# A change to a kernel

A Trainium2 kernel in raw Bass. Each change is traced through the code before it is run; then its result is given, and at the end why.

## The inputs

From the reference program:

~~~python
D_MODEL = 2048
BATCH = 1
SEQ = 256
DEPTH = 2
EPS = 1e-6
NEG_INF = -1e30
HEAD_DIM_A = 64
N_Q_HEADS_A = (D_MODEL // 2) // HEAD_DIM_A
N_KV_HEADS_A = N_Q_HEADS_A // 8
Q_PER_KV_A = N_Q_HEADS_A // N_KV_HEADS_A
WIDTH_A = N_Q_HEADS_A * HEAD_DIM_A
KV_WIDTH_A = N_KV_HEADS_A * HEAD_DIM_A
WINDOW = 128
CHUNK_B = 128
WIDTH_B = D_MODEL // 2
N_GROUPS_B = 8
GROUP_B = WIDTH_B // N_GROUPS_B
HEAD_K_C = 128
HEAD_V_C = 128
WIDTH_C = D_MODEL // 2
N_HEADS_C = WIDTH_C // HEAD_V_C
KEY_WIDTH_C = N_HEADS_C * HEAD_K_C
WIDTH_D = D_MODEL // 2
N_HEADS_D = 4
KEY_WIDTH_D = WIDTH_D // 2
HEAD_K_D = KEY_WIDTH_D // N_HEADS_D
HEAD_V_D = WIDTH_D // N_HEADS_D
GATE_RANK_D = 16
GATE_LOGIT_NORM_D = 16.0
LA_CHUNK = 64
PLE_DIM = 256
N_EVEN = (DEPTH + 1) // 2
N_ODD = DEPTH // 2
EVEN_SPLITS = (WIDTH_A, KV_WIDTH_A, KV_WIDTH_A, WIDTH_A, WIDTH_B, WIDTH_B, WIDTH_B)
IN_EVEN = sum(EVEN_SPLITS)
IN_ODD = sum(ODD_SPLITS)
MIX_EVEN = WIDTH_A + WIDTH_B
MIX_ODD = WIDTH_C + WIDTH_D
def setup_inputs(seed: int = 0) -> dict:
    key = jax.random.key(seed)
    ks = jax.random.split(key, 24)
    f32 = jnp.float32
    nrm = lambda k, shape, scale: jax.random.normal(k, shape, f32) * scale
    gain = lambda k, shape: 1.0 + 0.02 * jax.random.normal(k, shape, f32)
    return {
        'x': nrm(ks[0], (BATCH, SEQ, D_MODEL), 1.0),
        'p': nrm(ks[1], (DEPTH, BATCH, SEQ, PLE_DIM), 1.0),
        'norm_mix': gain(ks[2], (DEPTH, D_MODEL)),
        'w_in_even': nrm(ks[3], (N_EVEN, D_MODEL, IN_EVEN), D_MODEL ** -0.5),
        'sinks_a': nrm(ks[4], (N_EVEN, N_Q_HEADS_A), 0.5),
        'vnorm_b': gain(ks[5], (N_EVEN, WIDTH_B)),
        'w_spatial_b': nrm(ks[6], (N_EVEN, N_GROUPS_B, CHUNK_B, CHUNK_B), CHUNK_B ** -0.5),
        'b_spatial_b': 1.0 + nrm(ks[7], (N_EVEN, N_GROUPS_B, CHUNK_B), 0.02),
        'w_out_even': nrm(ks[8], (N_EVEN, MIX_EVEN, D_MODEL), MIX_EVEN ** -0.5),
        'w_in_odd': nrm(ks[9], (N_ODD, D_MODEL, IN_ODD), D_MODEL ** -0.5),
        'lower_bounds_c': nrm(ks[10], (DEPTH, KEY_WIDTH_C), 0.5),
        'onorm_c': gain(ks[11], (N_ODD, WIDTH_C)),
        'w_gate_up_d': nrm(ks[12], (N_ODD, GATE_RANK_D, KEY_WIDTH_D), GATE_RANK_D ** -0.5),
        'b_gate_d': nrm(ks[13], (N_ODD, KEY_WIDTH_D), 0.1),
        'onorm_d': gain(ks[14], (N_ODD, WIDTH_D)),
        'w_out_odd': nrm(ks[15], (N_ODD, MIX_ODD, D_MODEL), MIX_ODD ** -0.5),
        'w_ple_proj': nrm(ks[16], (DEPTH, PLE_DIM, D_MODEL), PLE_DIM ** -0.5),
        'ple_norm': gain(ks[17], (DEPTH, D_MODEL)),
        'ple_gate_norm': gain(ks[18], (DEPTH, D_MODEL)),
        'w_ple_gate': nrm(ks[19], (DEPTH, D_MODEL, D_MODEL), D_MODEL ** -0.5),
        'final_norm': gain(ks[20], (D_MODEL,)),
    }
def setup_inputs(seed=0):
    import zlib
    import numpy as np
    out = dict(_drawn_inputs(seed))
    spreads = {}
    factors = {'norm_mix': 2.688,
     'sinks_a': 35.23,
     'vnorm_b': 28.745,
     'b_spatial_b': 8.0,
     'onorm_c': 200.0,
     'b_gate_d': 4.55,
     'onorm_d': 200.0,
     'ple_norm': 93.127,
     'ple_gate_norm': 64.0,
     'final_norm': 23.783}
    for name, (base, spread) in spreads.items():
        noise = np.random.default_rng([zlib.crc32(name.encode()), seed]).standard_normal(out[name].shape)
        drawn = base * np.exp(spread * noise) if base else spread * noise
        out[name] = __import__('jax').numpy.asarray(drawn.astype(out[name].dtype))
    for name, factor in factors.items():
        out[name] = (out[name] * factor).astype(out[name].dtype)
    return out
~~~

## The kernel

This version passes the check below. Parts that the changes do not touch are left out, as marked.

~~~python
from contextlib import ExitStack
import concourse.bass as bass
from concourse import mybir
P = 128
F32 = mybir.dt.float32
F32R = mybir.dt.float32r
I32 = mybir.dt.int32
ALU = mybir.AluOpType
ACT = mybir.ActivationFunctionType
AX = mybir.AxisListType
EPS = 1e-6
NEG_INF = -1e30
D_MODEL = 2048
SEQ = 256
TILES = SEQ // P
KT = D_MODEL // P
COLS = 512
K_PER_SLOT = 2
SLOTS = KT // K_PER_SLOT
RING = 4
CHUNKS = D_MODEL // COLS
PLE = 256
HEADS_A, KV_A, HD_A = 16, 2, 64
GROUPS_B = 8
WIDTH_B = D_MODEL // 2
LEVELS = (128, 64, 32, 16, 8, 4, 2, 1)
SCALE_LA = float(P) ** -0.5
LN_LEAST = 2.0 ** -63
EVEN_IN = [(1024, 256), (0, 512), (512, 512)] + [(1280 + 512 * i, 512) for i in range(8)]
# ... lines 30 to 35 left out
C_MIX, C_GATE, C_ONORM = 0, 2 * KT, 4 * KT
C_BSP = C_ONORM + KT
C_LB = C_BSP + GROUPS_B
C_BG = C_LB + 16
N_ROWS = C_BG + 4
PLAN = ([("in0", i) for i in range(len(EVEN_IN))] + [("e0", i) for i in range(CHUNKS)]
        + [("out0", i) for i in range(CHUNKS)] + [("gate0", i) for i in range(CHUNKS)]
        + [("in1", i) for i in range(len(ODD_IN))]
        + [("e1", i) for i in range(CHUNKS)] + [("out1", i) for i in range(CHUNKS)]
        + [("gate1", i) for i in range(CHUNKS)])
NUMBER = {c: n for n, c in enumerate(PLAN)}
def slots_of(c):
    return 1 if c[0] in ("e0", "e1") else SLOTS
# ... lines 49 to 55 stand in the diff
M0_USES = ([f"S{u}" for u in range(len(UNITS))]
           + [f"A{n}{a}" for n in range(GROUPS_LA) for a in ["d0", "d1", *range(len(LEVELS))]] + [f"AV{i}" for i in (1, 3, 5, 7)])
M1_USES = [f"O{u}" for u in range(len(UNITS))] + [f"mix{i}" for i in range(4)] + ["up0", "up1"] + [f"AV{i}" for i in (0, 2, 4, 6)]
T_NO, M0_NO, M1_NO = ({u: i for i, u in enumerate(x)} for x in (T_USES, M0_USES, M1_USES))
SPLITS = {**{f"x{c}": (0, 4 * c, C_MIX + 4 * c) for c in range(CHUNKS)}, "p0": ("p", 0, None),
          "ya0": (1, 0, None), "ya1": (1, 4, None), "yb0": (1, 8, None), "yb1": (1, 12, None),
          **{f"out0{c}": (0, 4 * c, C_GATE + 4 * c) for c in range(CHUNKS)},
          **{f"gate0{c}": (1, 4 * c, C_MIX + KT + 4 * c) for c in range(CHUNKS)},
          "p1": ("p", 0, None), **{f"yo{c}": (0, 4 * c, C_ONORM + 4 * c) for c in range(CHUNKS)},
          **{f"out1{c}": (1, 4 * c, C_GATE + KT + 4 * c) for c in range(CHUNKS)}}
SPLIT_NO = {u: i for i, u in enumerate(["x0", "x1", "x2"] + [u for u in T_USES[1:] if u in SPLITS])}
STATS = [("X", 2, D_MODEL), ("V", 4, WIDTH_B), ("E0", 8, D_MODEL), ("H0", 8, D_MODEL), ("H1", 8, D_MODEL),
         ("E1", 8, D_MODEL), ("H2", 8, D_MODEL), ("H3", 8, D_MODEL)]
# ... lines 69 to 75 stand in the diff
    return SLOTS * (O_F[n] + 1) + 1
def av_place(i):
    return AT_AV + SLOTS * (i // 2) + 2 * (i % 2)
def av_heads(i):
    c = i // 2
    return (4, P, 4 * c) if c < 2 else (2, 2 * P, 8 + 2 * (c - 2))
def trunk(nc, x, p, norm_mix, w_in_even, sinks_a, vnorm_b, w_spatial_b, b_spatial_b, w_out_even,
          w_in_odd, lower_bounds_c, onorm_c, w_gate_up_d, b_gate_d, onorm_d, w_out_odd,
          w_ple_proj, ple_norm, ple_gate_norm, w_ple_gate, final_norm, out):
    with ExitStack() as ctx:
        def sb(name, shape, dt=F32):
            return ctx.enter_context(nc.sbuf_tensor(name, shape, dt))
        def sem(name):
            return ctx.enter_context(nc.semaphore(name))
        raw = sb("raw", [P, RING, K_PER_SLOT * COLS])
        whi = sb("whi", [P, RING, K_PER_SLOT * COLS], F32R)
        wlo = sb("wlo", [P, RING, K_PER_SLOT * COLS], F32R)
        h = sb("h", [P, TILES, D_MODEL])
# ... lines 94 to 98 left out
        ident = sb("ident", [P, P])
        ones = sb("ones", [P, P])
        cols = sb("cols", [P, N_ROWS])
# ... lines 102 to 127 left out
        rows = work[0:N_ROWS, 7680:7680 + P]
        level_buf = [flat(e)[:, 1024 * i:1024 * (i + 1)] for i in range(4)]
        wsp = part(11776, GROUPS_B, P)
# ... lines 131 to 140 left out
        O = part(11776, TILES, D_MODEL)
        pin1 = part(0, TILES, PLE)
        sgate = [part(5120 + 1024 * i, TILES, COLS) for i in range(2)]
        gbc = work[:, 13824:15872]
        ms = small[:, 0:64].rearrange("p (r t c) -> p r t c", r=8, t=2)
# ... lines 146 to 151 left out
        nmax, dsink, esink, psumr, rinv = (heads_of(136 + 32 * i, HEADS_A) for i in range(5))
        oms, ovar, orstd = (heads_of(296 + 24 * i, 12) for i in range(3))
        lb_max, lb_a, lb_b, lb_sum, lb, omlb = (small[:, 368 + 8 * i:376 + 8 * i] for i in range(6))
        acc = [[ctx.enter_context(nc.psum_tensor(f"acc{a}{t}", [P, COLS], F32)) for t in range(2)] for a in range(2)]
        T = [ctx.enter_context(nc.psum_tensor(f"T{i}", [P, COLS], F32)) for i in range(2)]
        M0 = ctx.enter_context(nc.psum_tensor("M0", [P, COLS], F32))
        M1 = ctx.enter_context(nc.psum_tensor("M1", [P, COLS], F32))
# ... lines 159 to 165 stand in the diff
            sem(n) for n in ("rows_in", "wsp_in", "p_in", "sink_in", "vgain_in", "up_in", "gain_in", "stored"))
        small_zero, ident_made, masks_made, kpad_zero, scores_zero = (
            sem(n) for n in ("small_zero", "ident_made", "masks_made", "kpad_zero", "scores_zero"))
        cols_full, cols_made, spatial_masked, lb_shifted, lb_exps = (
            sem(n) for n in ("cols_full", "cols_made", "spatial_masked", "lb_shifted", "lb_exps"))
        squares, mean_made, rstd_made = sem("squares"), sem("mean_made"), sem("rstd_made")
        kpad_made, scores_shifted, probs_made, ga_made, y_gated, v_normed = (
            sem(n) for n in ("kpad_made", "scores_shifted", "probs_made", "ga_made", "y_gated", "v_normed"))
        sig_made, f_made, ln_made, abs_made, lv_sub, lv_exp, lv_mul, o_squares, o_rstd = (
            sem(n) for n in ("sig_made", "f_made", "ln_made", "abs_made", "lv_sub", "lv_exp", "lv_mul",
                             "o_squares", "o_rstd"))
        e_scaled, h_gated, h_gained = sem("e_scaled"), sem("h_gated"), sem("h_gained")
        normed = [sem("normed0"), sem("normed1")]
        dve_step, act_step, pool_step = sem("dve_step"), sem("act_step"), sem("pool_step")
        def source(c, s):
# ... lines 181 to 189 left out
            r0 = s * K_PER_SLOT * P
            return w[r0:r0 + K_PER_SLOT * P, c0:c0 + n].rearrange("(k p) n -> p k n", p=P)
        def slot_view(ring, c, s):
            n = EVEN_IN[c[1]][1] if c[0] == "in0" else ODD_IN[c[1]][1] if c[0] == "in1" else COLS
            r = (FIRST_SLOT[c] + s) % RING
            return ring[:, r, 0:K_PER_SLOT * n].rearrange("p (k n) -> p k n", n=n)
# ... lines 196 to 199 left out
        def wait_use(eng, s, table, name):
            eng.wait_ge(s, table[name] + 1)
        def wait_rstd(eng, name):
            eng.wait_ge(rstd_made, STAT_NO[name] + 1)
        banks = {"x1": (M0, M1), "x2": acc[1]}
        def av_bank(i):
            return (M1, m1_full, m1_read, M1_NO) if i % 2 == 0 else (M0, m0_full, m0_read, M0_NO)
        def level_views(a, m):
            return a.rearrange("p (b z m) -> p b z m", z=2, m=m)
# ... lines 209 to 230 stand in the diff
            sp.dma_start(vgain, vnorm_b[0].partition_broadcast(P)).then_inc(vgain_in, 16)
            weights(PLAN[0], RING)
            for c in PLAN[1:]:
                weights(c)
                if c == ("out0", 0):
                    wait_use(sp, m1_read, M1_NO, "mix3")
                    sp.dma_start(gbc, ple_norm[0].partition_broadcast(P)).then_inc(gain_in, 16)
                    sp.dma_start(upw[:], w_gate_up_d[0]).then_inc(up_in, 16)
                    wait_use(sp, t_full, T_NO, "ya1")
                    sp.dma_start(pin1, p[1, 0].rearrange("(t p) d -> p t d", p=P)).then_inc(p_in, 16)
                if c == ("out1", 0):
                    wait_use(sp, t_full, T_NO, "yo3")
                    sp.dma_start(gbc, ple_norm[1].partition_broadcast(P)).then_inc(gain_in, 16)
                if c == ("gate1", 0):
                    sp.wait_ge(e_scaled, 2 * CHUNKS)
                    sp.dma_start(gbc, final_norm.partition_broadcast(P)).then_inc(gain_in, 16)
            for half in range(2):
                for t in range(TILES):
                    sp.wait_ge(normed[t], half + 1)
                    cs = slice(half * 1024, (half + 1) * 1024)
                    sp.dma_start(out[0, t * P:(t + 1) * P, cs], e[:, t, cs]).then_inc(stored, 16)
            sp.wait_ge(stored, 16 * 2 * TILES)
        @block.tensor
        def _(pe):
            def take_T(name):
                if T_NO[name]:
                    pe.wait_ge(t_read, T_NO[name])
            def turn(name, src):
                B = banks.get(name, T)
                if B is T:
                    take_T(name)
                for k in range(4):
                    for t in range(TILES):
# ... lines 264 to 269 stand in the diff
                for k in range(PLE // P):
                    for t in range(TILES):
                        last = nc.tensor.transpose(T[0][:, k * SEQ + t * P:k * SEQ + (t + 1) * P],
                                                   src[:, t, k * P:(k + 1) * P], ident[:])
                last.then_inc(t_full, 1)
            def slot(c, s, hi, lo):
# ... lines 276 to 279 left out
                for k in range(k_n):
                    first, final = s == 0 and k == 0, s == slots_of(c) - 1 and k == k_n - 1
                    for t in range(TILES):
                        o = acc[NUMBER[c] % 2][t][:, 0:w]
                        xh, xl = (b[:, K_PER_SLOT * s + k, t * P:(t + 1) * P] for b in (hi, lo))
                        nc.tensor.matmul(o, xh, wl[:, k, :], start=first, stop=False)
                        nc.tensor.matmul(o, xl, wh[:, k, :], start=False, stop=False)
                        last = nc.tensor.matmul(o, xh, wh[:, k, :], start=False, stop=final)
                last.then_inc(slot_used, 1)
            def chunk(c, buf, late=None, between=lambda s: None):
                if NUMBER[c] >= 2:
                    wait_read(pe, PLAN[NUMBER[c] - 2])
# ... lines 292 to 297 stand in the diff
                wait_use(pe, t_read, T_NO, f"p{layer}")
                for i in range(CHUNKS):
                    wait_read(pe, PLAN[NUMBER[(f"e{layer}", i)] - 2])
                    slot((f"e{layer}", i), 0, phi, plo)
            def scores(u):
                b, heads = UNITS[u]
                if u == 0:
                    wait_use(pe, t_read, T_NO, "q1")
# ... lines 306 to 312 left out
            def turn_probs(u):
                pe.wait_ge(probs_made, u + 1)
                take_T(f"P{u}")
                for i in range(4):
                    last = nc.tensor.transpose(T[0][:, i * P:(i + 1) * P], Pm[:, u % 2, i * P:(i + 1) * P], ident[:])
                last.then_inc(t_full, 1)
            def values(u):
                b, heads = UNITS[u]
                wait_use(pe, t_read, T_NO, f"P{u}")
                if u:
                    wait_use(pe, m1_read, M1_NO, f"O{u - 1}")
                for i, hd in enumerate(heads):
                    v0 = P + (hd // 8) * HD_A
                    for j in range(b + 1):
                        q = (i * (b + 1) + j) * P
                        last = nc.tensor.matmul(M1[:, i * HD_A:(i + 1) * HD_A], PT[:, u % 2, q:q + P],
                                                kv[:, j, v0:v0 + HD_A], start=(j == 0), stop=(j == b))
                last.then_inc(m1_full, 1)
            def mix(i):
                t, half = i // 2, i % 2
                pe.wait_ge(m1_read, M1_NO[f"mix{i}"])
                for g in range(4 * half, 4 * half + 4):
                    last = nc.tensor.matmul(M1[:, (g % 4) * P:(g % 4 + 1) * P], wT[:, g, :],
                                            v_b[:, t, g * P:(g + 1) * P], start=True, stop=True)
# ... lines 337 to 342 stand in the diff
                    pe.wait_ge(wsp_in, 16)
                    take_T("wsp")
                    for g in range(GROUPS_B):
                        last = nc.tensor.transpose(T[g // 4][:, (g % 4) * P:(g % 4 + 1) * P], wsp[:, g, :], ident[:])
                    last.then_inc(t_full, 1)
                if at == AT_K:
                    pe.wait_ge(kpad_made, 1)
                    take_T("k")
                    for g in range(KV_A):
                        for z in range(2):
                            for t in range(TILES):
                                last = nc.tensor.transpose(T[g][:, z * SEQ + t * P:z * SEQ + (t + 1) * P],
                                                           kpad[:, t, g, z, :], ident[:])
                    last.then_inc(t_full, 1)
                for c in range(2):
                    if at == AT_Q + SLOTS * c:
                        wait_read(pe, ("in0", E_Q + c))
                        turn(f"q{c}", qo[:, :, c * COLS:(c + 1) * COLS])
                for u in range(len(UNITS)):
# ... lines 362 to 371 left out
                for m in range(4):
                    if at == AT_MIX + m:
                        if m == 0:
                            pe.wait_ge(v_normed, TILES)
# ... lines 376 to 380 left out
            def level(n, i):
                m, X = LEVELS[i], level_buf[i % 4]
# ... lines 383 to 419 left out
            def odd(i, s):
                at = SLOTS * i + s
                if at == 2:
                    pe.wait_ge(h_gated, CHUNKS)
# ... lines 424 to 426 left out
                for n in range(GROUPS_LA):
                    b = group_start(n)
                    if at == b + G_F:
                        wait_read(pe, ("in1", O_F[n]))
                        turn(f"f{n}", zf)
                        if n == 2:
                            pe.wait_ge(up_in, 16)
# ... lines 434 to 448 left out
                if at == AT_GLR:
                    wait_read(pe, ("in1", O_GLR))
                    take_T("glr")
                    for t in range(TILES):
                        last = nc.tensor.transpose(T[0][0:GLR, t * P:(t + 1) * P], glr[:, t, :], ident[:])
                    last.then_inc(t_full, 1)
# ... lines 455 to 457 left out
                for c in range(2):
                    if at == AT_YO + SLOTS * c:
                        turn_o(c)
            def turn_out(layer, c):
                wait_read(pe, (f"out{layer}", c))
                turn(f"out{layer}{c}", h[:, :, c * COLS:(c + 1) * COLS])
            def turn_gate(c):
# ... lines 465 to 476 stand in the diff
            pe.wait_ge(y_gated, 4)
            turn("yb1", u_b[:, :, COLS:2 * COLS])
            for c in range(CHUNKS):
                chunk(("out0", c), 1, late=None if c else "yb1",
                      between=lambda s: turn_out(0, c - 1) if c and s == 2 else None)
            for c in range(CHUNKS):
# ... lines 483 to 490 left out
            for c in range(CHUNKS):
                chunk(("out1", c), 0, late=None if c else "yo3",
                      between=lambda s: turn_out(1, c - 1) if c and s == 2 else turn_o(3) if c == 0 and s == 3 else None)
            for c in range(CHUNKS):
# ... lines 495 to 497 left out
        def _(act):
            steps = [0]
            sq_n, o_sq_n = [0], [0]
            def link(ins):
                steps[0] += 1
                ins.then_inc(act_step, 1)
                act.wait_ge(act_step, steps[0])
            def split_w(c, s):
                n = FIRST_SLOT[c] + s
                act.wait_ge(landed[n % RING], 16 * (n // RING + 1))
                if n >= RING:
                    act.wait_ge(slot_used, n - RING + 1)
                nc.scalar.activation(slot_view(whi, c, s), slot_view(raw, c, s), ACT.Copy).then_inc(hi_made, 1)
            def split_T(name):
                buf, k0, gain = SPLITS[name]
                B = banks.get(name, T)
                if B is T:
                    wait_use(act, t_full, T_NO, name)
                else:
                    act.wait_ge(x_turned, ["x1", "x2"].index(name) + 1)
                if gain is None:
                    hi = phi if buf == "p" else bhi[buf]
                    for i in range(1 if buf == "p" else 2):
                        last = nc.scalar.activation(hi[:, k0 + 2 * i:k0 + 2 * i + 2, :].rearrange("p a b -> p (a b)"),
                                                    T[i][:], ACT.Copy)
                else:
                    if gain == C_MIX:
                        act.wait_ge(cols_made, 1)
                    for k in range(4):
                        last = nc.scalar.activation(bhi[buf][:, k0 + k, :], B[k // 2][:, (k % 2) * SEQ:(k % 2 + 1) * SEQ],
                                                    ACT.Copy, scale=cols[:, gain + k:gain + k + 1])
                last.then_inc(t_hi, 1)
            def square(src, dst):
                if sq_n[0]:
                    act.wait_ge(squares, sq_n[0])
# ... lines 533 to 535 left out
                nc.scalar.activation(junk[:, 0:src.shape[-1]], src, ACT.Square, accum_out=dst).then_inc(squares, 1)
            def square_chunk(src, stat, c):
                for t in range(TILES):
                    square(src[:, t, c * COLS:(c + 1) * COLS], ms[:, STAT_NO[stat], t, c:c + 1])
            def read_out(c, dst, func, stat):
                wait_chunk(act, c)
                wait_rstd(act, stat)
                for t in range(TILES):
                    last = nc.scalar.activation(dst(t), acc[NUMBER[c] % 2][t][:, 0:dst(t).shape[-1]], func,
                                                scale=rstd[:, STAT_NO[stat], t:t + 1])
                last.then_inc(acc_read[NUMBER[c] % 2], 1)
            def softmax(u):
                b, heads = UNITS[u]
                act.wait_ge(scores_shifted, u + 1)
                nk = P * (b + 1)
                for i, hd in enumerate(heads):
                    s = Pm[:, u % 2, i * nk:(i + 1) * nk]
                    nc.scalar.activation(s, s, ACT.Exp, bias=nmax[:, b, hd:hd + 1], accum_out=psumr[:, b, hd:hd + 1])
                hs = slice(heads[0], heads[-1] + 1)
# ... lines 555 to 560 stand in the diff
                    act.wait_ge(lb_shifted, 1)
                    nc.scalar.activation(small[:, 376:392], small[:, 376:392], ACT.Exp).then_inc(lb_exps, 1)
                if s == 1 and i:
                    c = i - 1
                    if c == E_KV:
                        read_out(("in0", c), lambda t: kv[:, t, :], ACT.Copy, "X")
                    for first, dst, func in ((E_Q, qo, ACT.Copy), (E_GA, ga, ACT.Copy), (E_U, u_b, ACT.Gelu),
                                             (E_VB, v_b, ACT.Gelu)):
                        if first <= c < first + 2:
                            o = (c - first) * COLS
                            read_out(("in0", c), lambda t: dst[:, t, o:o + COLS], func, "X")
                    if c == E_GB:
                        read_out(("in0", c), lambda t: sg0[:, t, :], ACT.Silu, "X")
                if at == AT_K + 2:
                    wait_use(act, t_full, T_NO, "k")
                    for g in range(KV_A):
                        last = nc.scalar.activation(kT[:, g].rearrange("p z n -> p (z n)"), T[g][:], ACT.Copy)
                    last.then_inc(t_read, 1)
                for c in range(2):
                    if at == AT_Q + SLOTS * c + 2:
                        wait_use(act, t_full, T_NO, f"q{c}")
# ... lines 582 to 584 left out
                        last.then_inc(t_read, 1)
                for u in range(len(UNITS)):
                    if at == AT_SCORES + 2 * u + 2:
                        softmax(u)
                    if at == AT_TURN + 2 * u + 2:
                        wait_use(act, t_full, T_NO, f"P{u}")
                        if u >= 2:
                            wait_use(act, m1_full, M1_NO, f"O{u - 2}")
                        nc.scalar.activation(PT[:, u % 2, :], T[0][:], ACT.Copy).then_inc(t_read, 1)
# ... lines 594 to 617 left out
            def square_gate(layer, c):
                act.wait_ge(h_gated, CHUNKS * layer + c + 1)
                square_chunk(h, f"H{2 * layer + 1}", c)
            def odd(i, s):
# ... lines 622 to 632 left out
                if at == AT_GLR + 2:
                    wait_use(act, t_full, T_NO, "glr")
                    nc.scalar.activation(glrT[:], T[0][0:GLR, 0:SEQ], ACT.Copy).then_inc(t_read, 1)
                for n in range(GROUPS_LA):
                    b = group_start(n)
                    if at == b + G_F + 2 and n < 2:
                        wait_use(act, t_full, T_NO, f"f{n}")
                        for j in range(2):
                            last = nc.scalar.activation(lv[:, 0, j * COLS:(j + 1) * COLS], T[j][:], ACT.Sigmoid)
                        last.then_inc(t_read, 1)
# ... lines 643 to 645 left out
                    if at == b + G_F + 2 and n == 2:
                        wait_use(act, t_full, T_NO, "f2")
# ... lines 648 to 650 left out
                        last.then_inc(t_read, 1)
# ... lines 652 to 661 left out
                    if at == b + G_Q + 2:
                        wait_use(act, t_full, T_NO, f"g{n}")
# ... lines 664 to 668 left out
                        last.then_inc(t_read, 1)
                    for j in range(len(LEVELS)):
                        if at == b + G_LEVEL + 2 * j - 3:
                            act.wait_ge(lv_sub, n * len(LEVELS) + j + 1)
                            X = level_buf[j % 4]
                            if j == 0:
# ... lines 675 to 677 left out
                                nc.scalar.activation(level_views(X, P)[:, :, 1, :], gg[:, :, P:SEQ], ACT.Exp).then_inc(lv_exp, 1)
                            else:
                                nc.scalar.activation(X, X, ACT.Exp).then_inc(lv_exp, 1)
# ... lines 681 to 689 left out
            def square_o(j):
# ... lines 691 to 693 left out
                act.wait_ge(squares, sq_n[0])
                for k in range(n_heads):
# ... lines 696 to 698 left out
                    nc.scalar.activation(junk[:, 0:dv], bank[:, k * dv:(k + 1) * dv], ACT.Square,
                                         accum_out=oms[:, j % 2, first + k:first + k + 1]).then_inc(o_squares, 1)
            def read_odd(c):
# ... lines 702 to 716 left out
                if c in (O_Q[0], O_F[0]):
                    wait_use(act, t_full, T_NO, "p1")
                elif c in O_Q or c in O_F:
                    wait_use(act, t_full, T_NO, f"g{O_Q.index(c) - 1}" if c in O_Q else f"f{O_F.index(c) - 1}")
                elif c < O_V + 2:
                    wait_use(act, t_full, T_NO, ("g2", "f2")[c - O_V])
# ... lines 723 to 726 left out
            def embed_and_out(layer, last_of_in):
# ... lines 728 to 731 left out
                for c in range(CHUNKS):
                    for s in range(SLOTS):
# ... lines 734 to 739 left out
                        elif layer:
# ... lines 741 to 744 left out
                            if s == 5:
                                split_T("yo3")
                            if s in (3, 4, 6, 7):
                                read_embed(layer, (3, 4, 6, 7).index(s))
                        else:
                            if s == 2:
                                split_T("yb1")
                            if s >= 4:
                                read_embed(layer, s - 4)
            def gate_phase(layer):
                for c in range(CHUNKS):
                    for s in range(SLOTS):
                        split_w((f"gate{layer}", c), s)
                        if s == 1 and c == 0:
                            read_outproj(layer, 3)
                        if s == 4 and c == 0:
                            split_T(f"out{layer}3")
                        if s == 1 and c:
                            read_gate(layer, c - 1)
                        if s == 3 and c:
# ... lines 765 to 783 stand in the diff
                read_out(("in0", E_GB + 1), lambda t: sg0[:, t, :], ACT.Silu, "X")
            embed_and_out(0, last_gate_b)
            gate_phase(0)
            for i in range(len(ODD_IN)):
                for s in range(SLOTS):
                    split_w(("in1", i), s)
# ... lines 790 to 795 left out
            act.wait_ge(h_gained, TILES * CHUNKS)
            for half in range(2):
                o = e[:, 1, half * 1024:(half + 1) * 1024]
                nc.scalar.activation(o, o, ACT.Copy, scale=rstd[:, STAT_NO["H3"], 1:2]).then_inc(normed[1], 1)
        @block.vector
        def _(dve):
            steps = [0]
            def link(ins):
                steps[0] += 1
                ins.then_inc(dve_step, 1)
                dve.wait_ge(dve_step, steps[0])
            def split_w(c, s):
                n = FIRST_SLOT[c] + s
                dve.wait_ge(hi_made, n + 1)
                if n >= RING:
                    dve.wait_ge(slot_used, n - RING + 1)
                nc.vector.tensor_tensor(slot_view(wlo, c, s), slot_view(raw, c, s), slot_view(whi, c, s).bitcast(F32),
                                        ALU.subtract).then_inc(lo_made, 1)
            def split_T(name):
                buf, k0, gain = SPLITS[name]
                dve.wait_ge(t_hi, SPLIT_NO[name] + 1)
                B = banks.get(name, T)
                hi, lo = (phi, plo) if buf == "p" else (bhi[buf], blo[buf])
                if gain is None:
                    for i in range(1 if buf == "p" else 2):
                        ks = slice(k0 + 2 * i, k0 + 2 * i + 2)
                        last = nc.vector.tensor_tensor(flat(lo[:, ks, :]), T[i][:], flat(hi[:, ks, :]).bitcast(F32),
                                                       ALU.subtract)
                else:
                    for k in range(4):
                        last = nc.vector.scalar_tensor_tensor(
# ... lines 827 to 834 stand in the diff
                nc.vector.tensor_reduce(mean[:, i, :], ms[:, i], AX.X, ALU.add).then_inc(mean_made, 1)
            def shift_scores(u):
                b, heads = UNITS[u]
                n, nk = len(heads), P * (b + 1)
                hs = slice(heads[0], heads[-1] + 1)
                wait_use(dve, m0_full, M0_NO, f"S{u}")
                if u >= 2:
                    wait_use(dve, t_full, T_NO, f"P{u - 2}")
# ... lines 843 to 847 left out
                link(nc.vector.tensor_reduce(nmax[:, b, hs], S, AX.X, ALU.max, negate=True))
                link(nc.vector.tensor_tensor(nmax[:, b, hs], nmax[:, b, hs], nsink[:, hs], ALU.min))
                nc.vector.tensor_tensor(dsink[:, b, hs], nmax[:, b, hs], nsink[:, hs], ALU.subtract).then_inc(scores_shifted, 1)
            def attention_out(u):
                b, heads = UNITS[u]
# ... lines 853 to 855 left out
                link(nc.vector.tensor_tensor(rinv[:, b, hs], psumr[:, b, hs], esink[:, b, hs], ALU.add))
                link(nc.vector.reciprocal(rinv[:, b, hs], rinv[:, b, hs]))
                wait_use(dve, m1_full, M1_NO, f"O{u}")
                o = qo[:, b, heads[0] * HD_A:(heads[-1] + 1) * HD_A].rearrange("p (n d) -> p n d", d=HD_A)
                nc.vector.tensor_tensor(o, M1[:, 0:n * HD_A].rearrange("p (n d) -> p n d", d=HD_A),
                                        rinv[:, b, hs].unsqueeze(2).to_broadcast([P, n, HD_A]), ALU.mult).then_inc(m1_read, 1)
            def gate_b(c):
                wait_read(dve, ("in0", E_GB + c))
                wait_use(dve, m1_read, M1_NO, "mix3")
                ub = u_b[:, :, c * COLS:(c + 1) * COLS]
# ... lines 866 to 871 stand in the diff
                    wait_use(dve, t_full, T_NO, "wsp")
                    for j in range(2):
                        last = nc.vector.tensor_copy(flat(wT[:, 4 * j:4 * j + 4, :]), T[j][:])
                    last.then_inc(t_read, 1)
                    dve.wait_ge(lb_exps, 1)
                    link(nc.vector.tensor_tensor(lb_sum, lb_a, lb_b, ALU.add))
                    link(nc.vector.reciprocal(lb_sum, lb_sum))
                    link(nc.vector.tensor_tensor(lb, lb_b, lb_sum, ALU.mult))
                    link(nc.vector.tensor_scalar(omlb, lb, -1.0, 1.0, ALU.mult, ALU.add))
                    dve.wait_ge(sink_in, 16)
                    link(nc.vector.tensor_scalar(nsink[:], nsink[:], -1.0, None, ALU.mult))
# ... lines 883 to 896 left out
                for c in range(2):
                    if at == AT_YA - 1 + c:
                        dve.wait_ge(ga_made, c + 1)
                        wait_use(dve, m1_read, M1_NO, f"O{len(UNITS) - 1}")
# ... lines 901 to 906 left out
                if at == AT_MIX - 1:
                    wait_rstd(dve, "V")
                    dve.wait_ge(vgain_in, 16)
# ... lines 910 to 939 left out
            def scale_embed(layer, i):
                if i == 0:
                    row_mean(f"E{layer}")
                    wait_rstd(dve, f"E{layer}")
                    dve.wait_ge(gain_in, 16 * (layer + 1))
# ... lines 945 to 959 left out
            def gain_h(i):
                if i == 0:
                    dve.wait_ge(gain_in, 48)
                dve.wait_ge(h_gated, CHUNKS + i + 1)
# ... lines 964 to 985 left out
            def exponents(n, i):
                m = LEVELS[i]
                g, X = level_views(flat(gg), m), level_views(level_buf[i % 4], m)
                ref = g[:, :, 0, m - 1:m].to_broadcast([P, g.shape[1], m])
                nc.vector.tensor_tensor(X[:, :, 0, :], ref, g[:, :, 0, :], ALU.subtract)
                nc.vector.tensor_tensor(X[:, :, 1, :], g[:, :, 1, :], ref, ALU.subtract).then_inc(lv_sub, 1)
# ... lines 992 to 1003 left out
            def odd(i, s):
# ... lines 1005 to 1012 left out
                for n in range(GROUPS_LA):
                    b = group_start(n)
                    if at == b + G_F + 2 and n < 2:
                        wait_use(dve, t_read, T_NO, f"f{n}")
# ... lines 1017 to 1057 left out
            def embed_and_out(layer, last_of_in):
# ... lines 1059 to 1064 left out
                for c in range(CHUNKS):
                    for s in range(SLOTS):
# ... lines 1067 to 1074 left out
                        else:
# ... lines 1076 to 1082 left out
                            if s == (5 if layer else 2):
                                split_T("yo3" if layer else "yb1")
                scale_embed(layer, 3)
            def gate_phase(layer):
                for c in range(CHUNKS):
                    for s in range(SLOTS):
                        split_w((f"gate{layer}", c), s)
                        if s == 1 and c == 0:
                            read_outproj(layer, 3)
                        if s == 4 and c == 0:
                            split_T(f"out{layer}3")
                            row_mean(f"H{2 * layer}")
                        if s == 2 and c:
                            apply_gate(layer, c - 1)
                        if s == 4 and c and layer == 0:
                            split_T(f"gate0{c - 1}")
            nc.vector.memset(small[:], 0.0).then_inc(small_zero, 1)
# ... lines 1100 to 1118 stand in the diff
            for i in range(len(ODD_IN)):
                for s in range(SLOTS):
                    split_w(("in1", i), s)
                    odd(i, s)
            embed_and_out(1, lambda: gate_o(5))
            gate_phase(1)
            apply_gate(1, 3)
            row_mean("H3")
            wait_rstd(dve, "H3")
            dve.wait_ge(h_gained, TILES * CHUNKS)
            for half in range(2):
                o = e[:, 0, half * 1024:(half + 1) * 1024]
                nc.vector.tensor_scalar(o, o, rstd[:, STAT_NO["H3"], 0:1], None, ALU.mult).then_inc(normed[0], 1)
        @block.gpsimd
        def _(pool):
            steps = [0]
            def link(ins):
                steps[0] += 1
                ins.then_inc(pool_step, 1)
                pool.wait_ge(pool_step, steps[0])
# ... lines 1139 to 1141 left out
            def root(name):
# ... lines 1143 to 1145 left out
                nc.gpsimd.tensor_tensor(rstd[:, i, :], var[:, i, :], mhalf[:, 0:TILES], ALU.pow).then_inc(rstd_made, 1)
            link(nc.gpsimd.memset(ident[:], 0.0))
            keep(ident[:], [[-1, P]], 0, 1, 1.0, ALU.not_equal).then_inc(ident_made, 1)
# ... lines 1149 to 1159 left out
            wait_use(pool, t_read, T_NO, "wsp")
# ... lines 1161 to 1164 left out
            wait_use(pool, t_full, T_NO, "yb1")
            nc.gpsimd.memset(ATd, 0.0).then_inc(scores_zero, 1)
            root("H1")
            for n in range(GROUPS_LA):
                for i, m in enumerate(LEVELS):
                    pool.wait_ge(lv_exp, n * len(LEVELS) + i + 1)
                    X, k, q = (level_views(a, m) for a in (level_buf[i % 4], flat(gk), flat(gq)))
                    nc.gpsimd.tensor_tensor(X[:, :, 0, :], X[:, :, 0, :], k[:, :, 0, :], ALU.mult)
                    nc.gpsimd.tensor_tensor(X[:, :, 1, :], X[:, :, 1, :], q[:, :, 1, :], ALU.mult).then_inc(lv_mul, 1)
# ... lines 1174 to 1197 left out
~~~

## The check

Each version is built for the chip and then run in the instruction-level simulator with its race detector on. The run must end, and the outputs must be finite and agree with the reference within bounds. A version can fail by a data race, a semaphore race, a deadlock, NaN or inf, wrong values, a read of memory that it has not written, or a refusal by the build. The simulator fills memory that was never written with NaN and refuses most reads of bytes that still belong to an earlier tile. The race detector takes semaphore waits and drains, with what follows from them, as order. Queue order serves between TensorE's matmuls and transposes, except in the row-tile case below; on another engine it does not order a compute instruction's write after an earlier compute instruction's read, whatever the distance. It also counts as data races, when nothing orders them, two engines on one PSUM bank and 32-partition quadrant, reads included; two matmuls from different row tiles of one tiling mode into one bank and quadrant; and two Pool instructions in which different Q7 cores both read or both write the same 16 partitions, the cores being counted from each operand's start partition. A wait on an engine's compute instruction covers its earlier compute instructions. Most reads of SBUF or PSUM bytes last written under another tensor's name are refused, padding included.

## Change 1, to the kernel above

~~~diff
--- before.py
+++ after.py
@@ -49,7 +49,7 @@
 FIRST_SLOT = {c: sum(slots_of(d) for d in PLAN[:n]) for n, c in enumerate(PLAN)}
 UNITS = ([(0, list(range(4 * u, 4 * u + 4))) for u in range(HEADS_A // 4)]
          + [(1, list(range(2 * u, 2 * u + 2))) for u in range(HEADS_A // 2)])
-T_USES = (["x0", "x3", "p0", "wsp", "k", "q0", "q1"] + [f"P{u}" for u in range(len(UNITS))]
+T_USES = (["x0", "x3", "cols", "k", "p0", "wsp", "q0", "q1"] + [f"P{u}" for u in range(len(UNITS))]
           + ["ya0", "ya1", "yb0", "yb1"] + [f"out0{c}" for c in range(CHUNKS)] + [f"gate0{c}" for c in range(CHUNKS)]
           + ["p1", "f0", "g0", "f1", "g1", "glr", "f2", "g2"] + [f"yo{c}" for c in range(CHUNKS)]
           + [f"out1{c}" for c in range(CHUNKS)])
@@ -69,7 +69,8 @@
 STAT_NO = {s[0]: i for i, s in enumerate(STATS)}
 AT_K, AT_Q, AT_SCORES, AT_TURN, AT_VALUES = 10, 18, 30, 33, 35
 AT_YA, AT_MIX, AT_YB = 62, 78, 85
-AT_P0, AT_SPATIAL = 2, 4
+SLOTS_PER_X = SLOTS // CHUNKS
+AT_COLS, AT_P0, AT_SPATIAL = 7, 12, 14
 AT_P1, AT_GLR, AT_AV, AT_YO = 5, 59, 99, 104
 G_F, G_Q, G_DIAG, G_LEVEL = 1, 4, 7, 10
 def group_start(n):
@@ -159,7 +160,7 @@
         landed = [sem(f"landed{i}") for i in range(RING)]
         hi_made, lo_made, slot_used = sem("hi_made"), sem("lo_made"), sem("slot_used")
         acc_read = [sem("acc_read0"), sem("acc_read1")]
-        t_full, t_read, t_hi, x_turned = sem("t_full"), sem("t_read"), sem("t_hi"), sem("x_turned")
+        t_full, t_read, t_hi, x_turned, x_split = (sem(n) for n in ("t_full", "t_read", "t_hi", "x_turned", "x_split"))
         m0_full, m0_read, m1_full, m1_read = sem("m0_full"), sem("m0_read"), sem("m1_full"), sem("m1_read")
         x_in = [sem(f"x_in{i}") for i in range(CHUNKS)]
         rows_in, wsp_in, p_in, sink_in, vgain_in, up_in, gain_in, stored = (
@@ -209,22 +210,25 @@
         block = ctx.enter_context(nc.Block())
         @block.sync
         def _(sp):
-            row = 0
-            for v in (norm_mix.rearrange("a b -> (a b)"), ple_gate_norm.rearrange("a b -> (a b)"), onorm_c[0], onorm_d[0],
-                      b_spatial_b[0].rearrange("a b -> (a b)"), lower_bounds_c.rearrange("a b -> (a b)"), b_gate_d[0]):
+            def row_load(row, v):
                 n = v.shape[0] // P
                 sp.dma_start(rows[row:row + n, :], v.rearrange("(r c) -> r c", c=P)).then_inc(rows_in, 16)
-                row += n
-            for c in range(CHUNKS):
-                sp.dma_start(h[:, :, c * COLS:(c + 1) * COLS],
-                             x[0, :, c * COLS:(c + 1) * COLS].rearrange("(t p) d -> p t d", p=P)).then_inc(x_in[c], 16)
+                return row + n
             def weights(c, first=0, end=SLOTS):
                 for s in range(first, min(end, slots_of(c))):
                     n = FIRST_SLOT[c] + s
                     if n >= RING:
                         sp.wait_ge(lo_made, n - RING + 1)
                     sp.dma_start(slot_view(raw, c, s), source(c, s)).then_inc(landed[n % RING], 16)
-            weights(PLAN[0], 0, RING)
+            row = row_load(0, norm_mix.rearrange("a b -> (a b)"))
+            for c in range(CHUNKS):
+                sp.dma_start(h[:, :, c * COLS:(c + 1) * COLS],
+                             x[0, :, c * COLS:(c + 1) * COLS].rearrange("(t p) d -> p t d", p=P)).then_inc(x_in[c], 16)
+                if K_PER_SLOT * c < RING:
+                    weights(PLAN[0], K_PER_SLOT * c, K_PER_SLOT * (c + 1))
+            for v in (ple_gate_norm.rearrange("a b -> (a b)"), onorm_c[0], onorm_d[0],
+                      b_spatial_b[0].rearrange("a b -> (a b)"), lower_bounds_c.rearrange("a b -> (a b)"), b_gate_d[0]):
+                row = row_load(row, v)
             sp.dma_start(pin0, p[0, 0].rearrange("(t p) d -> p t d", p=P)).then_inc(p_in, 16)
             sp.dma_start(wsp, w_spatial_b[0].rearrange("g t s -> t g s")).then_inc(wsp_in, 16)
             sp.dma_start(nsink[:], sinks_a[0].partition_broadcast(P)).then_inc(sink_in, 16)
@@ -264,6 +268,9 @@
                         last = nc.tensor.transpose(B[k // 2][:, (k % 2) * SEQ + t * P:(k % 2) * SEQ + (t + 1) * P],
                                                    src[:, t, k * P:(k + 1) * P], ident[:])
                 last.then_inc(t_full if B is T else x_turned, 1)
+            def turn_x(c):
+                pe.wait_ge(x_in[c], 16)
+                turn(f"x{c}", h[:, :, c * COLS:(c + 1) * COLS])
             def turn_p(name, src, loads):
                 pe.wait_ge(p_in, 16 * loads)
                 take_T(name)
@@ -292,6 +299,12 @@
                 for s in range(SLOTS):
                     if s == SLOTS - 2 and late:
                         wait_use(pe, t_read, T_NO, late)
+                    if c == PLAN[0] and s % SLOTS_PER_X == 0:
+                        k = s // SLOTS_PER_X
+                        if f"x{k}" in T_NO:
+                            wait_use(pe, t_read, T_NO, f"x{k}")
+                        else:
+                            pe.wait_ge(x_split, k)
                     slot(c, s, bhi[buf], blo[buf])
                     between(s)
             def embed(layer):
@@ -337,6 +350,12 @@
                 last.then_inc(m1_full, 1)
             def even(i, s):
                 at = SLOTS * i + s
+                if at < SLOTS - 2 * SLOTS_PER_X and (s + 1) % SLOTS_PER_X == 0:
+                    turn_x((s + 1) // SLOTS_PER_X + 1)
+                if at == AT_COLS:
+                    pe.wait_ge(rows_in, 16 * 7)
+                    take_T("cols")
+                    nc.tensor.transpose(T[0][:, 0:N_ROWS], rows, ident[0:N_ROWS, 0:N_ROWS]).then_inc(t_full, 1)
                 if at == AT_P0:
                     turn_p("p0", pin0, 1)
                 if at == AT_SPATIAL:
@@ -465,12 +484,11 @@
                 pe.wait_ge(h_gated, c + 1)
                 turn(f"gate0{c}", h[:, :, c * COLS:(c + 1) * COLS])
             pe.wait_ge(ident_made, 1)
-            pe.wait_ge(rows_in, 16 * 7)
-            nc.tensor.transpose(acc[0][0][:, 0:N_ROWS], rows, ident[0:N_ROWS, 0:N_ROWS]).then_inc(cols_full, 1)
-            for c in range(CHUNKS):
-                pe.wait_ge(x_in[c], 16)
-                turn(f"x{c}", h[:, :, c * COLS:(c + 1) * COLS])
-            wait_use(pe, t_read, T_NO, "x3")
+            pe.wait_ge(rows_in, 16)
+            nc.tensor.transpose(M1[:, 0:C_GATE], rows[0:C_GATE, :], ident[0:C_GATE, 0:C_GATE]).then_inc(cols_full, 1)
+            turn_x(0)
+            pe.wait_ge(cols_made, 1)
+            turn_x(1)
             for i in range(len(EVEN_IN)):
                 chunk(("in0", i), 0, between=lambda s: even(i, s))
             embed(0)
@@ -555,6 +573,13 @@
                 nc.scalar.activation(esink[:, b, hs], dsink[:, b, hs], ACT.Exp).then_inc(probs_made, 1)
             def even(i, s):
                 at = SLOTS * i + s
+                if at in (SLOTS - 1, SLOTS):
+                    if at == SLOTS - 1:
+                        act.wait_ge(small_zero, 1)
+                    t = at - SLOTS + 1
+                    nc.scalar.activation(e[:, t, :], h[:, t, :], ACT.Square,
+                                         accum_out=ms[:, STAT_NO["X"], t, 0:1]).then_inc(squares, 1)
+                    sq_n[0] += 1
                 if at == AT_P0 + 2:
                     split_T("p0")
                 if at == AT_SPATIAL + 2:
@@ -765,19 +790,11 @@
                             square_gate(layer, c - 1)
                         if s == 4 and c and layer == 0:
                             split_T(f"gate0{c - 1}")
-            for s in range(RING):
-                split_w(PLAN[0], s)
-            for c in range(CHUNKS):
-                split_T(f"x{c}")
-            act.wait_ge(small_zero, 1)
-            for t in range(TILES):
-                nc.scalar.activation(e[:, t, :], h[:, t, :], ACT.Square,
-                                     accum_out=ms[:, STAT_NO["X"], t, 0:1]).then_inc(squares, 1)
-                sq_n[0] += 1
             for i in range(len(EVEN_IN)):
                 for s in range(SLOTS):
-                    if i or s >= RING:
-                        split_w(("in0", i), s)
+                    if i == 0 and s % SLOTS_PER_X == 0:
+                        split_T(f"x{s // SLOTS_PER_X}")
+                    split_w(("in0", i), s)
                     even(i, s)
             def last_gate_b():
                 act.wait_ge(y_gated, 3)
@@ -827,8 +844,7 @@
                             out=lo[:, k0 + k, :], in0=B[k // 2][:, (k % 2) * SEQ:(k % 2 + 1) * SEQ],
                             scalar=cols[:, gain + k:gain + k + 1], in1=hi[:, k0 + k, :].bitcast(F32),
                             op0=ALU.mult, op1=ALU.subtract)
-                if B is T:
-                    last.then_inc(t_read, 1)
+                last.then_inc(t_read if B is T else x_split, 1)
             def row_mean(name):
                 i = STAT_NO[name]
                 dve.wait_ge(squares, sum(n for _, n, _ in STATS[:i + 1]))
@@ -866,6 +882,15 @@
                 nc.vector.tensor_tensor(ub, ub, sg0, ALU.mult).then_inc(y_gated, 1)
             def even(i, s):
                 at = SLOTS * i + s
+                if at == AT_COLS + 1:
+                    row_mean("X")
+                if at == AT_COLS + 2:
+                    wait_use(dve, t_full, T_NO, "cols")
+                    nc.vector.tensor_copy(cols[:, C_GATE:N_ROWS], T[0][:, C_GATE:N_ROWS]).then_inc(t_read, 1)
+                    wait_use(dve, t_read, T_NO, "cols")
+                    link(nc.vector.tensor_tensor(lb_max, cols[:, C_LB:C_LB + 8], cols[:, C_LB + 8:C_LB + 16], ALU.max))
+                    nc.vector.tensor_tensor(lb_a, cols[:, C_LB:C_LB + 8], lb_max, ALU.subtract)
+                    nc.vector.tensor_tensor(lb_b, cols[:, C_LB + 8:C_LB + 16], lb_max, ALU.subtract).then_inc(lb_shifted, 1)
                 if at == AT_P0 + 2:
                     split_T("p0")
                 if at == AT_SPATIAL + 2:
@@ -1100,19 +1125,13 @@
             dve.wait_ge(small_zero, 1)
             link(nc.vector.memset(mhalf, -0.5))
             dve.wait_ge(cols_full, 1)
-            link(nc.vector.tensor_copy(cols[:], acc[0][0][:, 0:N_ROWS]))
-            link(nc.vector.tensor_tensor(lb_max, cols[:, C_LB:C_LB + 8], cols[:, C_LB + 8:C_LB + 16], ALU.max))
-            nc.vector.tensor_tensor(lb_a, cols[:, C_LB:C_LB + 8], lb_max, ALU.subtract).then_inc(cols_made, 1)
-            nc.vector.tensor_tensor(lb_b, cols[:, C_LB + 8:C_LB + 16], lb_max, ALU.subtract).then_inc(lb_shifted, 1)
-            for s in range(RING):
-                split_w(PLAN[0], s)
-            for c in range(CHUNKS):
-                split_T(f"x{c}")
-            row_mean("X")
+            nc.vector.tensor_copy(cols[:, 0:C_GATE], M1[:, 0:C_GATE]).then_inc(cols_made, 1)
+            dve.wait_ge(cols_made, 1)
             for i in range(len(EVEN_IN)):
                 for s in range(SLOTS):
-                    if i or s >= RING:
-                        split_w(("in0", i), s)
+                    if i == 0 and s % SLOTS_PER_X == 0:
+                        split_T(f"x{s // SLOTS_PER_X}")
+                    split_w(("in0", i), s)
                     even(i, s)
             embed_and_out(0, lambda: gate_b(1))
             gate_phase(0)
~~~

### Trace

1. Hunks in order.
- T_USES: "cols" is added, and "k" moves before "p0" and "wsp". This renumbers t_full/t_read for bank pair T.
- Constants: SLOTS_PER_X = 8/4 = 2, AT_COLS = 7, AT_P0 = 12, AT_SPATIAL = 14.
- Semaphores: x_split is new.
- Sync queue: one row load (norm_mix), then x chunks mixed with the first 4 weight slots, then the six other row loads. All seven row loads increment rows_in.
- PE: turn_x added; chunk waits on x0..x3; even() turns x2, x3 and cols; the prologue transposes 32 rows into M1 after rows_in >= 16, then turns x0 and x1.
- ACT: squares of x move to at 7 and 8; split_T(x) is interleaved with split_w.
- DVE: x_split increments; row_mean("X") moves to at 8; the rest of cols and the lb work move to at 9; the prologue copies cols[:, 0:32] only.

2. Does the order of T uses match the new table? PE uses T for x0 in the prologue. `at < SLOTS - 2 * SLOTS_PER_X` is at < 4, so at = 1 turns x2 (banks acc[1]) and at = 3 turns x3 (T). Then come cols at 7, k at 10, p0 at 12, wsp at 14, q0 at 18. T_NO gives x0 0, x3 1, cols 2, k 3, p0 4, wsp 5, q0 6, which agrees. The readers are DVE x0, DVE x3, DVE cols (at 9), ACT k (at 12), DVE p0 (at 14), DVE wsp (at 16). Each t_read increment follows its own t_full, and each turn waits for the previous read through take_T. No two of them are open together.

3. SPLIT_NO is x0 0, x1 1, x2 2, then x3 3, p0 4. ACT and DVE call split_T(x0..x3) before slots 0, 2, 4, 6 and p0 at 14. The t_hi counts hold.

4. Are the bhi/blo reads in chunk 0 covered? s=0 waits t_read >= 1 (x0), s=2 waits x_split >= 1, s=4 waits x_split >= 2, s=6 waits t_read >= 2 (x3). Only DVE increments x_split, once for x1 and once for x2, each after t_hi. The last read of acc[1] (x2) is therefore before s=4, and chunk 1 writes acc[1] only from at 8. Bank acc[0], used by chunk 0, is no longer used for cols at all.

5. M1 holds the first cols transpose. `pe.wait_ge(cols_made, 1)` stands before turn_x(1), which writes M0 and M1, and the DVE copy from M1 increments cols_made. The bank is clean there. A PSUM read by VectorE is legal, and the output of 32 columns lies in one bank.

6. Can the front part deadlock? DVE: small_zero, cols_full, cols_made, then t_hi >= 1. ACT: t_full >= 1, cols_made, then x0's hi parts. PE after turn_x(1) waits t_read 1 and gets it from DVE. ACT split_T(x1) needs x_turned 1, given in the prologue. ACT split_T(x2), before slot 4, needs x_turned 2, given by PE at at=1, which needs only slots 0 and 1. ACT split_T(x3) needs t_full 2, given at at=3, whose take_T needs t_read >= 1. Slot 4's split_w needs slot_used 1. No cycle shows.

7. Squares: ACT at 7 waits small_zero, squares t=0, and at 8 squares t=1. DVE at 8 waits squares >= 2 and then makes the mean. The first rstd use is ACT at 9 (in0 chunk 0), after both. ACT's split_w(8) needs slot_used >= 5, which PE gives without rstd. This closes.

8. cols beyond column 32: DVE copies at 9 after t_full for cols, and waits its own t_read >= 3 before reading back. The k increment would be number 4 and follows take_T("k"), so it cannot meet that wait instead. lb_shifted arrives at 9; ACT's wait on it is in partly left-out code near the spatial step. The x splits and gate0 use C_MIX + up to 31, inside 0:32. The C_GATE columns are needed only at out0, many t_full links later.

9. Now the DMA side of the removed and altered waits. The old code waited `rows_in, 16 * 7`: the total of all seven loads, so which load finished first did not matter. The late use at AT_COLS still waits 112, the total. The new prologue has `pe.wait_ge(rows_in, 16)`, then reads `rows[0:C_GATE, :]`. norm_mix has 4096/128 = 32 rows = C_GATE, so the rows are the right ones if load 0 is the one that landed.

10. What keeps loads 1..6 from incrementing rows_in before load 0 is done? Sync issues load 0, x chunk 0, slots 0 and 1, x chunk 1, slots 2 and 3, x chunks 2 and 3, then load 1. In weights(), `if n >= RING: sp.wait_ge(lo_made, ...)` does not fire for n = 0..3. So the queue executes no wait at all between load 0 and load 6. The Trainium skill's DMA page says that completion is not FIFO per issuing engine, and that two DMAs in flight sharing one semaphore can fill each other's count, with one semaphore per in-flight slot required. Load 0 has 32 rows and load 2 has 8, so they even spread over different numbers of engines.

11. Does any other order close this? PE's wait on ident_made concerns Pool only. x_in[0] is waited after the transpose, not before. These other shared semaphores in printed code are separated: landed[n % RING] by lo_made, p_in's second load by t_full "ya1", gain_in by m1_read, t_full and e_scaled. Nothing of that kind stands for rows_in. The wait at 16 can be met by increments of loads 1..6.

12. The consequence is also an unordered read of rows against load 0's write, since a count of 16 does not prove load 0. In a simulated run load 0 may well finish first, so values may look right; the detector judges the wait itself. Both views rest on the same line; the ambiguous wait is the root.

13. Remaining places: rows must stay intact until at 7, while the first read_out is at 9. Placement of pin0 and kpad in work is left out and not guessed at. kpad_made's producer is also not printed, but DVE does not wait for p0 or wsp before at 14, so the move of k ahead of them adds no visible cycle.

14. Weighing: the PSUM banks, T numbering and x_split chain close. The one fault found is `pe.wait_ge(rows_in, 16)` with seven loads in flight on rows_in, met at the start of the kernel on every schedule. The forecast is a semaphore race, with a data race on rows as the next likely name for it.

Verdict before the run: it fails with a semaphore race (chance of passing: 14 in 100).

### Result

The version failed with a semaphore race.

~~~text
SemaphoreRace: SP (I-61) increments semaphore 122:rows_in from 16 to 32 and is not ordered after PE (I-773)'s wait for it >= 16, which can be met by SP (I-52) (incremented it to 16) and also by this update: on hardware the wait may pass after either.
~~~

## Trying a fix

Step 10 found it: I-773 is `pe.wait_ge(rows_in, 16)`, I-52 the `norm_mix` load meant to bring 0 to 16, and I-61 a later row load whose 16 to 32 can fill that count. The first load needs its own semaphore.

~~~diff
--- before.py
+++ after.py
@@ -164,4 +164,5 @@
         m0_full, m0_read, m1_full, m1_read = sem("m0_full"), sem("m0_read"), sem("m1_full"), sem("m1_read")
         x_in = [sem(f"x_in{i}") for i in range(CHUNKS)]
+        mix_in = sem("mix_in")
         rows_in, wsp_in, p_in, sink_in, vgain_in, up_in, gain_in, stored = (
             sem(n) for n in ("rows_in", "wsp_in", "p_in", "sink_in", "vgain_in", "up_in", "gain_in", "stored"))
@@ -211,7 +212,7 @@
         @block.sync
         def _(sp):
-            def row_load(row, v):
+            def row_load(row, v, loaded=rows_in):
                 n = v.shape[0] // P
-                sp.dma_start(rows[row:row + n, :], v.rearrange("(r c) -> r c", c=P)).then_inc(rows_in, 16)
+                sp.dma_start(rows[row:row + n, :], v.rearrange("(r c) -> r c", c=P)).then_inc(loaded, 16)
                 return row + n
             def weights(c, first=0, end=SLOTS):
@@ -221,5 +222,5 @@
                         sp.wait_ge(lo_made, n - RING + 1)
                     sp.dma_start(slot_view(raw, c, s), source(c, s)).then_inc(landed[n % RING], 16)
-            row = row_load(0, norm_mix.rearrange("a b -> (a b)"))
+            row = row_load(0, norm_mix.rearrange("a b -> (a b)"), mix_in)
             for c in range(CHUNKS):
                 sp.dma_start(h[:, :, c * COLS:(c + 1) * COLS],
@@ -354,5 +355,5 @@
                     turn_x((s + 1) // SLOTS_PER_X + 1)
                 if at == AT_COLS:
-                    pe.wait_ge(rows_in, 16 * 7)
+                    pe.wait_ge(rows_in, 16 * 6)
                     take_T("cols")
                     nc.tensor.transpose(T[0][:, 0:N_ROWS], rows, ident[0:N_ROWS, 0:N_ROWS]).then_inc(t_full, 1)
@@ -485,5 +486,5 @@
                 turn(f"gate0{c}", h[:, :, c * COLS:(c + 1) * COLS])
             pe.wait_ge(ident_made, 1)
-            pe.wait_ge(rows_in, 16)
+            pe.wait_ge(mix_in, 16)
             nc.tensor.transpose(M1[:, 0:C_GATE], rows[0:C_GATE, :], ident[0:C_GATE, 0:C_GATE]).then_inc(cols_full, 1)
             turn_x(0)
~~~

Only the `norm_mix` load raises `mix_in`, so 16 proves those 32 rows. The other six raise `rows_in` to 96, the full total that PE awaits at `AT_COLS`, having already waited for `mix_in`. One more semaphore is a small risk. A larger one is a hidden fault from reading `rows` as late as `AT_COLS`, since other uses of `work` are left out. The printed bank and split order closes, so a pass is likely. Chance of passing: 80 in 100.

The patched version passed the check.

The pass confirms the separate semaphore and both new counts together. It does not test either count alone, and the patched version was not run on a chip. This is a cure: the early transpose waits only for the load it reads. No overlap and no part of the change is given up. The later fault feared at `AT_COLS` did not appear, and no other printed wait needs the same mending.

## Why change 1 failed

The deciding rule for a `>=` wait on a semaphore that several DMAs raise is that an increment which the wait does not count must be ordered after that wait or after the increments that the wait counts. I-61 is ordered after neither. Before the change, `16 * 7` was the total of all the loads, so no single load had to be told from the others.

A chip could be harmed: the Trainium skill's DMA page says completion is not FIFO and that two in-flight DMAs can fill one count before the first has landed. PE could then transpose gains that have not arrived.

The trace in hindsight. The forecast was right. Step 10 decided it, with step 9 supplying the changed count and step 11 finding no order that closes it. Two side remarks of step 8 are false. It places ACT's `lb_shifted` wait in partly left-out code, but it is printed, under `if at == AT_SPATIAL + 2:`, so at 16, after DVE's increment at 9. It says that the `C_GATE` columns are needed only at out0, but `SPLITS` gives those from `C_GATE + KT` to `out1`, which comes later still. The result settles steps 10 and 11. The data race on `rows` that steps 12 and 14 allow for was not reported; the patched version has neither fault, since `mix_in` belongs to one load alone. Step 13 left open the place of pin0 and the producer of `kpad_made`, which rest on left-out lines; the passing run finds no fault there.

To carry over. When a wait takes only a partial count of a semaphore that several DMAs raise, check that the increment of every DMA outside that count is ordered after the wait or after the increments that the wait counts. Otherwise add such an order, or give the early load its own semaphore.
